# A change to a kernel

A Trainium2 kernel in raw Bass. Each change is traced through the code before it is run; then its result is given, and at the end why.

## The inputs

From the reference program:

~~~python
D_MODEL = 1024
BATCH = 1
SEQ = 512
DEPTH = 2
N_A_LAYERS = DEPTH // 2
N_B_LAYERS = DEPTH - N_A_LAYERS
PLE_DIM = 256
D_FF = 4 * D_MODEL
NORM_EPS = 1e-6
RWKV_HEAD = 64
RWKV_HEADS = D_MODEL // RWKV_HEAD
DECAY_LORA = max(32, int(round(D_MODEL ** 0.5 * 1.8 / 32)) * 32)
AAA_LORA = max(32, int(round(D_MODEL ** 0.5 * 1.8 / 32)) * 32)
GATE_LORA = max(32, int(round(0.6 * D_MODEL ** 0.8 / 32)) * 32)
GN_EPS = 64e-5
DIFF_HEAD = 64
DIFF_HEADS = D_MODEL // (2 * DIFF_HEAD)
DIFF_QK = DIFF_HEADS * 2 * DIFF_HEAD
DIFF_V = DIFF_HEADS * 2 * DIFF_HEAD
Q_BLOCK = 128
N_BUCKETS = 32
MAX_DIST = 128
kernel_name = "yoco_rwkv7_diffattn_hybrid"
_drawn_inputs = setup_inputs
def setup_inputs(seed: int = 0) -> dict:
    key = jax.random.key(seed)
    ks = iter(jax.random.split(key, 40))
    nrm = lambda shape, s: jax.random.normal(next(ks), shape, jnp.float32) * s
    uni = lambda shape, lo, hi: jax.random.uniform(next(ks), shape, jnp.float32, lo, hi)
    D, NA, NB = D_MODEL, N_A_LAYERS, N_B_LAYERS
    return {
        "x": nrm((BATCH, SEQ, D), 1.0),
        "p": nrm((DEPTH, BATCH, SEQ, PLE_DIM), 1.0),
        "norm_g": 1.0 + nrm((DEPTH, 3, D), 0.05),
        "mlp_w1": nrm((DEPTH, D, D_FF), D ** -0.5),
        "mlp_w2": nrm((DEPTH, D_FF, D), D_FF ** -0.5),
        "ple_w_up": nrm((DEPTH, PLE_DIM, D), PLE_DIM ** -0.5),
        "ple_w_gate": nrm((DEPTH, D, D), D ** -0.5),
        "rwkv_mix": uni((NA, 6, D), 0.0, 1.0),
        "rwkv_w_rkvo": nrm((NA, 4, D, D), D ** -0.5),
        "rwkv_w0": uni((NA, D), -4.0, 1.0),
        "rwkv_w1": nrm((NA, D, DECAY_LORA), D ** -0.5),
        "rwkv_w2": nrm((NA, DECAY_LORA, D), 0.5 * DECAY_LORA ** -0.5),
        "rwkv_a0": nrm((NA, D), 0.1),
        "rwkv_a1": nrm((NA, D, AAA_LORA), D ** -0.5),
        "rwkv_a2": nrm((NA, AAA_LORA, D), AAA_LORA ** -0.5),
        "rwkv_g1": nrm((NA, D, GATE_LORA), D ** -0.5),
        "rwkv_g2": nrm((NA, GATE_LORA, D), GATE_LORA ** -0.5),
        "rwkv_k_k": 0.85 + nrm((NA, D), 0.05),
        "rwkv_k_a": 1.0 + nrm((NA, D), 0.05),
        "rwkv_r_k": nrm((NA, RWKV_HEADS, RWKV_HEAD), 0.1),
        "rwkv_ln_w": 1.0 + nrm((NA, D), 0.05),
        "rwkv_ln_b": nrm((NA, D), 0.02),
        "kv_norm_g": 1.0 + nrm((D,), 0.05),
        "w_k_shared": nrm((D, DIFF_QK), D ** -0.5),
        "w_v_shared": nrm((D, DIFF_V), D ** -0.5),
        "k_norm_g": 1.0 + nrm((DIFF_HEAD,), 0.05),
        "diff_w_q": nrm((NB, D, DIFF_QK), D ** -0.5),
        "diff_q_norm_g": 1.0 + nrm((NB, DIFF_HEAD), 0.05),
        "diff_lam": nrm((NB, 4, DIFF_HEAD), 0.1),
        "diff_subln_g": 1.0 + nrm((NB, 2 * DIFF_HEAD), 0.05),
        "diff_w_o": nrm((NB, DIFF_V, D), DIFF_V ** -0.5),
        "rel_bias": nrm((N_BUCKETS, DIFF_HEADS), 0.5),
    }
def setup_inputs(seed=0):
    import zlib
    import numpy as np
    out = dict(_drawn_inputs(seed))
    spreads = {}
    factors = {'rwkv_w1': 2.931,
     'rwkv_w2': 2.918,
     'rwkv_a0': 2.71,
     'rwkv_k_k': 4.864,
     'rwkv_ln_b': 4.792,
     'kv_norm_g': 2.918,
     'k_norm_g': 5.953,
     'diff_q_norm_g': 5.622,
     'diff_lam': 7.351,
     'diff_subln_g': 3.316}
    for name, (base, spread) in spreads.items():
        noise = np.random.default_rng([zlib.crc32(name.encode()), seed]).standard_normal(out[name].shape)
        drawn = base * np.exp(spread * noise) if base else spread * noise
        out[name] = __import__('jax').numpy.asarray(drawn.astype(out[name].dtype))
    for name, factor in factors.items():
        out[name] = (out[name] * factor).astype(out[name].dtype)
    return out
~~~

## The kernel

This version passes the check below. Parts that the changes do not touch are left out, as marked.

~~~python
import math
from contextlib import ExitStack
import numpy as np
import concourse.bass as bass
from concourse import mybir
F32 = mybir.dt.float32
F32R = mybir.dt.float32r
ALU = mybir.AluOpType
ACT = mybir.ActivationFunctionType
AX = mybir.AxisListType
P = 128
D = 1024
S = 512
CT = D // P
# ... lines 15 to 18 left out
CH = 64
QUAD = 4
NQ = CT * S // (CH * QUAD)
BL = 32
HALF = NQ // 2
# ... lines 24 to 30 left out
NV = 20
# ... lines 32 to 34 left out
C_EVEN = C_QUAR + BL
C_ODD = C_EVEN + BL // 2
C_DGA = C_ODD + BL // 2
C_DGB = C_DGA + BL
C_TRS = C_DGB + BL
C_EX2 = C_TRS + 2 * CH
C_SEG = C_EX2 + P
C_END = C_SEG + S
C_CEN = C_END
# ... lines 44 to 47 left out
def shape_constants():
# ... lines 49 to 53 left out
    c[:, C_QUAR:C_QUAR + BL] = ((i[:, None] % BL) == np.arange(BL)[None, :]) & ((i // BL) % 2 == 1)[:, None]
    c[:, C_EVEN:C_ODD] = ((i // BL) % 2 == 0)[:, None]
    c[:, C_ODD:C_DGA] = ((i // BL) % 2 == 1)[:, None]
    upper = (i % BL)[:, None] < np.arange(BL)[None, :]
    c[:, C_DGA:C_DGA + BL] = upper & ((i // BL) % 2 == 0)[:, None]
    c[:, C_DGB:C_DGB + BL] = upper & ((i // BL) % 2 == 1)[:, None]
# ... lines 60 to 90 left out
N_W1, N_A1, N_G1, N_WA2, N_K, N_R, N_V, N_G2, N_WO = 0, 1, 2, 3, 4, 8, 12, 16, 17
# ... lines 92 to 95 left out
def trunk(nc, x, p, norm_g, mlp_w1, mlp_w2, ple_w_up, ple_w_gate, rwkv_mix, rwkv_w_rkvo, rwkv_w0, rwkv_w1,
# ... lines 97 to 101 left out
    with ctx:
# ... lines 103 to 105 left out
        def at(name, offset, shape, dtype=F32):
            size = int(np.prod(shape[1:])) * 4
            assert offset + size <= slab_bytes, (name, offset, size)
            return nc.alloc_sbuf_tensor_at(name, shape, dtype, offset=base + offset)
        W_RAW, W_HI, W_LO, XH, XL, XX = 0, 16384, 32768, 49152, 65536, 81920
        ST, HIDH, HIDL, RSTD, TMP, CST = 98816, 180736, 186880, 193024, 195072, 203264
        wraw = at("wraw", W_RAW, [P, 2, 2048])
        whi = at("whi", W_HI, [P, 2, 2048], F32R)
        wlo = at("wlo", W_LO, [P, 2, 2048], F32R)
        xh = at("xh", XH, [P, CT, S], F32R)
        xl = at("xl", XL, [P, CT, S], F32R)
        X = at("X", XX, [P, CT, S + 4])
        lora_h = at("lora_h", HIDH, [P, 3, S], F32R)
        lora_l = at("lora_l", HIDL, [P, 3, S], F32R)
        rate_h = at("rate_h", ST + 2 * 16384 + 4 * 2048, [P, S], F32R)
        rate_l = at("rate_l", ST + 2 * 16384 + 5 * 2048, [P, S], F32R)
        rstd = at("rstd", RSTD, [P, S])
        tmp = at("tmp", TMP, [P, 4, S])
# ... lines 124 to 129 stand in the diff
        gC = small[:, 20:84]
        eps_n, eps_g, eps_0 = small[:, 84:85], small[:, 85:86], small[:, 86:87]
        lamf = small[:, 87:88]
        st_n, st_l, st_r = (small[:, 116 + 6 * k:122 + 6 * k] for k in range(3))
        lamw = small[:, 108:112]
        subg = small[:, 160:161]
        qk_gain = small[:, 161:162]
        one_col = small[:, 162:178]
        St = at("St", ST, [P, 5, CT, S])
        LW, R_, K_, A_, V_ = range(5)
        xtok = at("xtok", ST + 2 * 16384, [P, TT, D])
        vrows = at("vrows", ST + 3 * 16384, [NV, D])
# ... lines 142 to 149 left out
        KV = [at(f"KV{k}", o, [P, QUAD, 4 * CH]) for k, o in enumerate((W_HI, W_LO + 8192, W_HI + 5120, W_LO + 13312))]
        TiT = [at(f"TiT{k}", o, [P, QUAD, CH]) for k, o in enumerate((W_HI + 4096, W_LO + 12288))]
        NB = HALF * QUAD
        inv_t = at("inv_t", W_RAW, [P, BL, BL])
        inv_p = at("inv_p", W_RAW + 12288, [P, 256])
        inv_d = [at("inv_d0", W_RAW + 4096, [P, NB, BL]), at("inv_d1", W_LO + 34816, [P, NB, BL])]
        inv_dt = [at("inv_dt0", W_RAW + 8192, [P, NB, BL]), at("inv_dt1", W_LO + 38912, [P, NB, BL])]
        inv_s = [at("inv_s0", TMP + 4096, [P, NB, BL]), inv_dt[1]]
        NL = [at("NL0", XX, [P, NB, P]), at("NL1", W_LO + 18432, [P, NB, P])]
        REST = W_LO + 43008
        Xc = at("Xc", REST, [P, QUAD, CH])
# ... lines 161 to 183 left out
        pb = [ctx.enter_context(nc.psum_tensor(f"pb{i}", [P, S], F32)) for i in range(8)]
        ident = cst[:, C_ID:C_ID + P]
        even, odd = cst[:, C_EVEN:C_EVEN + 1], cst[:, C_ODD:C_ODD + 1]
        ex2 = cst[:, C_EX2:C_EX2 + P]
        bones = cst[:, C_BONES:C_BONES + P]
        ones = cst[:, C_ONES:C_ONES + P]
        tri = cst[:, None, C_TRS:C_TRS + 2 * CH].to_broadcast([P, QUAD, 2 * CH])
        dg_a = cst[:, None, C_DGA:C_DGA + BL].to_broadcast([P, NB, BL])
        dg_b = cst[:, None, C_DGB:C_DGB + BL].to_broadcast([P, NB, BL])
        tri_r = cst[:, None, C_TRS + CH:C_TRS + 2 * CH].to_broadcast([P, QUAD, CH])
        names = """gnc_in raw0 raw1 w_hi w_lo pe_step cst_in cst2_in x_in0 x_in1 x_in2 x_in3 rows_in hrows_in x2_in p_in lam_in hot_in
            rel_in bvec_out strip_in out_st x_tr x_sq x_rt x_rs x_dg dx par_tr par_ev small_set gains lam_s lam_e
# ... lines 196 to 202 stand in the diff
            hid_f hid_hi hid_rdy sq_rdy p_tr p_hi p_rdy sig upd far_row bv_mm bv_ev
            qk_sq qk_ps qk_rt qk_rs qk_n q_ps v_tr v_ev s_mm lg pexp rec scaled at_rdy at_tr at_ev o_mm o_cp o_sq o_ps o_rt o_rs ob_ps o_f
            fin_tr fin_ev""".split()
        sem = {n: ctx.enter_context(nc.semaphore(n)) for n in names}
        s = type("Sems", (), sem)
        s.x_in = [sem[f"x_in{t}"] for t in range(TT)]
        s.vz, s.vb, s.z_mm, s.z_ev, s.u_mm, s.u_ev, s.grown, s.h_ev, s.y_mm, s.y_ev = (
            (sem[n + "0"], sem[n + "1"])
            for n in ("vz", "vb", "z_mm", "z_ev", "u_mm", "u_ev", "grown", "h_ev", "y_mm", "y_ev"))
        def vec(c, v):
            return PV[:, c, v:v + 1]
# ... lines 214 to 217 left out
        ROWS = (slice(0, HD), slice(HD, P))
        SWAP = (slice(HD, P), slice(0, HD))
        def units_of(q):
            return QUAD * (q // HALF), slice((q % HALF) * CH, (q % HALF + 1) * CH)
        def pair_of(x, i, k):
            return QUAD * (k // HALF) + 2 * x + i
# ... lines 224 to 229 left out
        def batch(b):
            q = b // 2 * 2
            return QUAD * (q // HALF) + 2 * (b % 2), slice((q % HALF) * CH, (q % HALF + 2) * CH)
        def b_rows(q, h):
            n0 = QUAD * (q % HALF)
            return NL[q // HALF][ROWS[h], n0:n0 + QUAD, 0:CH]
# ... lines 236 to 242 left out
        def _(sp):
            for t in range(TT):
                sp.dma_start(xtok[:, t, :], x[0, t * P:(t + 1) * P, :]).then_inc(s.x_in[t], 16)
            raw = (s.raw0, s.raw1)
            def slot_free(n):
                sp.wait_ge(s.w_lo, n - 1)
            def load(n, par, parts):
                for dst, src in parts:
                    sp.dma_start(dst, src).then_inc(raw[par], 16)
# ... lines 252 to 265 left out
            def square(w, n0):
                with sp.Fori(0, 2) as i:
                    for h in range(2):
                        sp.wait_ge(s.w_lo, n0 + 2 * i + h - 1)
                        v = block_rows(w, 2 * i + h)
                        for q in range(2):
                            sp.dma_start(cols(wraw[:, (n0 + h) % 2, :], 256)[:, 4 * q:4 * q + 4, :],
                                         v[:, 4 * q:4 * q + 4, :]).then_inc(raw[(n0 + h) % 2], 16)
            def mlp(layer, n0):
                for half in range(2):
                    m0 = n0 + 16 * half
                    with sp.Fori(0, 4) as i:
                        for h in range(2):
                            sp.wait_ge(s.w_lo, m0 + 2 * i + h - 1)
                            v = block_rows(mlp_w1[layer], 8 * half + 2 * i + h)
                            for q in range(2):
                                sp.dma_start(cols(wraw[:, (m0 + h) % 2, :], 256)[:, 4 * q:4 * q + 4, :],
                                             v[:, 4 * q:4 * q + 4, :]).then_inc(raw[(m0 + h) % 2], 16)
                    m0 += 8
                    with sp.Fori(0, 4) as i:
                        for h in range(2):
                            sp.wait_ge(s.w_lo, m0 + 2 * i + h - 1)
                            rows = mlp_w2[layer][half * 2048 + h * 1024:half * 2048 + (h + 1) * 1024, :]
                            v = block_rows(rows, i)
                            for q in range(2):
                                sp.dma_start(cols(wraw[:, (m0 + h) % 2, :], 256)[:, 4 * q:4 * q + 4, :],
                                             v[:, 4 * q:4 * q + 4, :]).then_inc(raw[(m0 + h) % 2], 16)
                    if half == 0:
                        sp.wait_ge(s.hid_rdy, 32 * layer + 16)
                        sp.dma_start(ptok[:, :, :], p[layer, 0].rearrange("(t p) d -> p t d", p=P)).then_inc(s.p_in, 16)
            def up(layer, n):
                slot_free(n)
                v = ple_w_up[layer].rearrange("(k p) n -> p k n", p=P)
                dst = cols(wraw[:, n % 2, :], 1024, 2)
                load(n, n % 2, [(dst[:, k:k + 1, :], v[:, k:k + 1, :]) for k in range(2)])
# ... lines 301 to 307 stand in the diff
            for t in range(TT):
                sp.dma_start(xtok2[:, t, :], x[0, t * P:(t + 1) * P, :]).then_inc(s.x2_in, 16)
            sp.wait_ge(s.inv_d, 4)
            sp.wait_ge(s.t5_mm, HALF)
            sp.wait_ge(s.tdg, HALF)
            slot_free(N_G2)
            load(N_G2, 0, [(r0[:, 0:1024], rwkv_g2[0][0:128, :]), (r0[:, 1024:2048], rwkv_g2[0][32:160, :])])
            square(rwkv_w_rkvo[0, 3], N_WO)
            mlp(0, L_MLP[0])
            up(0, L_MLP[0] + 32)
            square(ple_w_gate[0], L_MLP[0] + 33)
            square(w_k_shared, N_KS)
            sp.wait_ge(s.bv_ev, 2)
            sp.dma_start(bias_rows, bvec[:, :]).then_inc(s.bvec_out, 16)
            sp.wait_ge(s.bvec_out, 16)
            for h in range(8):
                src = bass.AP(bias_rows.tensor, 640 * h, [[1, P], [1, S]])
                sp.dma_start(strip[:, h, :], src).then_inc(s.strip_in, 16)
# ... lines 326 to 331 left out
            for c in range(CT // 2):
                sp.wait_ge(s.fin_ev, 2 * (c + 1))
                sp.dma_start(out[0].rearrange("(t p) d -> p t d", p=P)[:, :, 256 * c:256 * (c + 1)],
                             OT[:, :, 256 * c:256 * (c + 1)]).then_inc(s.out_st, 16)
            sp.wait_ge(s.out_st, 16 * (CT // 2))
        @block.gpsimd
        def _(pool):
# ... lines 339 to 344 left out
            pool.dma_start(cst[:, C_QUAR:C_END], consts[:, C_QUAR:C_END]).then_inc(s.cst2_in, 16)
            def low(n, par, rng, first):
# ... lines 347 to 349 left out
                if rng.stop == 2048:
                    front = slice(0, 1024)
                    pool.tensor_tensor(wlo[:, par, front], wraw[:, par, front], whi[:, par, front].bitcast(F32),
                                       ALU.subtract)
                    rng = slice(1024, 2048)
                pool.tensor_tensor(wlo[:, par, rng], wraw[:, par, rng], whi[:, par, rng].bitcast(F32),
                                   ALU.subtract).then_inc(s.w_lo, 1)
            low(0, 0, slice(0, 1024), True)
            for k in range(CT):
                pool.wait_ge(s.h_ready, k + 1)
                if k == 0:
                    pool.wait_ge(s.x_edge, 1)
                pool.tensor_tensor(St[:, V_, k, :], X[:, k, 3:3 + S], X[:, k, 4:4 + S], ALU.subtract).then_inc(s.dx, 1)
            low(1, 1, slice(0, 1024), True)
            low(2, 0, slice(0, 2048), False)
            low(3, 1, slice(0, 1024), False)
            def lows(n0, n1):
                assert (n1 - n0) % 2 == 0
                with pool.Fori(0, (n1 - n0) // 2) as i:
                    for h in range(2):
                        low(n0 + 2 * i + h, (n0 + h) % 2, slice(0, 2048), False)
            lows(N_K, N_V + 4)
# ... lines 372 to 377 stand in the diff
                    pool.wait_ge(s.u_mm[1], q - 1)
                pool.tensor_scalar(TiT[q % 2][:, :, 0:BL], inv_dt[q // HALF][:, QUAD * (q % HALF):QUAD * (q % HALF + 1), :],
                                   even, even, ALU.mult, ALU.mult).then_inc(s.tdg, 1)
            def lower_mask(q):
                pool.wait_ge(s.inv_d, 2 * (q // HALF) + 1)
                part = inv_d[q // HALF][:, QUAD * (q % HALF):QUAD * (q % HALF + 1), :]
                pool.tensor_scalar(part, part, even, even, ALU.mult, ALU.mult).then_inc(s.lo_ev, 1)
            def mask_answers(q):
                pool.wait_ge(s.nl_raw, q + 1)
                lrb = NL[q // HALF][:, QUAD * (q % HALF):QUAD * (q % HALF + 1), CH:P]
                pool.tensor_tensor(lrb, lrb, tri_r, ALU.mult).then_inc(s.nl_mask, 1)
            for q in range(NQ):
# ... lines 390 to 392 left out
            for k in range(2):
                pool.wait_ge(s.y_mm[k], NQ - 1)
            low(N_G2, 0, slice(0, 2048), False)
            for k in range(2):
                pool.wait_ge(s.y_mm[k], NQ)
            low(N_WO, 1, slice(0, 2048), False)
            lows(N_WO + 1, L_MLP[0] + 31)
            low(L_MLP[0] + 31, 0, slice(0, 2048), False)
            low(L_MLP[0] + 32, 1, slice(0, 2048), False)
# ... lines 402 to 418 left out
            low(L_MLP[1] + 32, 0, slice(0, 2048), False)
            lows(L_MLP[1] + 33, N_ALL)
        @block.tensor
        def _(pe):
# ... lines 423 to 434 left out
            for c in range(CT):
                if c == 1:
                    pe.wait_ge(s.rows_in, 160)
                    for k in range(CT):
                        pe.transpose(pb[7][:, k * NV:(k + 1) * NV], vrows[:, k * P:(k + 1) * P], ident[0:NV, 0:NV])
                    pe.wait_ge(s.hrows_in, 80)
                    pe.transpose(pb[7][:, CT * NV:CT * NV + 3], hrows[:, :], ident[0:3, 0:3]).then_inc(s.par_tr, 1)
# ... lines 442 to 452 left out
            def dense_block(n, par, pair, width=2, x_base=None, hook=None, rows=None):
                pe.wait_ge(s.w_lo, n + 1)
# ... lines 455 to 468 left out
            pe.wait_ge(s.w_lo, 4)
            pe.wait_ge(s.lora_rdy, 4)
            for g in range(8):
                if g == 0:
                    pe.wait_ge(s.dense_a, 2)
                elif g == 1:
# ... lines 475 to 491 left out
            def kk_spread(c):
                def f():
# ... lines 494 to 496 left out
                    r = slice(32 * (c % 4), 32 * (c % 4) + 32)
                    mm(pb[(6, 7, 4)[c % 3]][:, :], ex2[r, :], rstd[r, :], start=True, stop=True).then_inc(s.kb_ps, 1)
                return f
            def b_score(q):
                def f():
                    c0, t = units_of(q)
                    if q == 0:
                        pe.wait_ge(s.prep, QUAD)
                        pe.wait_ge(s.dense_v, QUAD)
# ... lines 506 to 509 left out
                    if 3 <= q < HALF:
                        pe.wait_ge(s.nl_raw, q - 2)
                    if HALF <= q < HALF + 2:
                        pe.wait_ge(s.nl_raw, HALF)
                    if q == HALF + 2:
                        pe.wait_ge(s.dense_a, 36)
                    if q >= HALF + 4:
                        pe.wait_ge(s.nl_raw, q - 3)
                    for u in range(QUAD):
                        for r in (slice(0, HD), slice(HD, P)):
                            ins = mm(pb[score_bank(q)][r, u * P:(u + 1) * P], St[r, A_, c0 + u, t], St[r, LW:R_ + 1, c0 + u, t],
                                     start=True, stop=True)
                    ins.then_inc(s.bs_mm, 1)
                return f
            def two_scores(q):
                def f():
                    b_score(q)()
                    b_score(q + 1)()
                return f
# ... lines 529 to 535 stand in the diff
                elif t < 6:
                    pe.wait_ge(s.dense_a, 20 + 2 * (t - 1))
                elif t < 10:
                    pe.wait_ge(s.dense_v, 2 * (t - 5))
                else:
                    pe.wait_ge(s.dense_a, 28 + 2 * (t - 9))
                dense_block(N_K + t, t % 2, 1 - t % 2, 2, {0: X_K, 4: X_R, 8: X_V}.get(t),
                            hooks.get(t))
            pe.wait_ge(s.prep, CT)
            pe.wait_ge(s.dense_v, 8)
            def unit(h):
                return ident[ROWS[h], ROWS[h]]
            def kv_turn(b):
                c, t = batch(b)
                if b:
                    pe.wait_ge(s.kv_ev, b)
                else:
                    pe.wait_ge(s.nl_raw, HALF)
# ... lines 554 to 556 left out
                ins.then_inc(s.kv_mm, 1)
            def k_score(q, u):
                c0, t = units_of(q)
                if u == 0:
                    if q:
                        pe.wait_ge(s.ll_ev, q)
# ... lines 563 to 567 left out
                if u == QUAD - 1:
                    ins.then_inc(s.ks_mm, 1)
            def b_turn(q):
                c0 = QUAD * (q // HALF)
                t = slice((q % HALF) * CH, (q % HALF + 2) * CH)
                if q:
                    pe.wait_ge(s.bt_ev, q)
                else:
                    pe.wait_ge(s.nl_raw, NQ)
                for u in range(QUAD):
                    ins = pe.transpose(pb[FB][:, u * P:(u + 1) * P], St[:, A_, c0 + u, t], ident)
                ins.then_inc(s.bt_mm, 1)
            def lower_times(q, u):
                hf, n0 = q // HALF, QUAD * (q % HALF)
                if u == 0:
                    pe.wait_ge(s.lo_ev, q + 1)
                    if q:
                        pe.wait_ge(s.tt_ev, q)
                    else:
                        pe.wait_ge(s.nl_raw, NQ)
                for h in range(2):
                    r = ROWS[h]
                    ins = mm(pb[FI][ROWS[h], u * BL:(u + 1) * BL], NL[hf][r, n0 + u, 0:CH], inv_d[hf][r, n0 + u, :],
                             start=True, stop=True)
                if u == QUAD - 1:
                    ins.then_inc(s.x5_mm, 1)
            def corner(q, u):
                hf, n0 = q // HALF, QUAD * (q % HALF)
                if u == 0:
                    pe.wait_ge(s.xb_ev, q + 1)
                    pe.wait_ge(s.inv_d, 2 * hf + 2)
                    if q == 0:
                        pe.wait_ge(s.x_unit, 1)
                for h in range(2):
                    r = ROWS[h]
                    ins = mm(pb[FI][ROWS[h], P + u * BL:P + (u + 1) * BL], Xc[r, u, :], inv_dt[hf][r, n0 + u, :],
                             start=True, stop=True)
                if u == QUAD - 1:
                    ins.then_inc(s.t5_mm, 1)
# ... lines 607 to 614 left out
            def value_z(x, k, i):
                if i == 0:
                    pe.wait_ge(s.kv_ev, 2 * (k // 2) + x + 1)
                    pe.wait_ge(s.ll_ev, k + 1)
# ... lines 619 to 670 left out
            def solve(x, k, i):
                if i == 0:
                    pe.wait_ge(s.z_ev[x], k + 1)
                    pe.wait_ge(s.tt_ev, k + 1)
# ... lines 675 to 680 left out
            def answer_y(x, k, i):
                if i == 0:
                    pe.wait_ge(s.u_ev[x], k + 1)
                    pe.wait_ge(s.nl_mask, k + 1)
                    pe.wait_ge(s.bt_ev, k + 1)
                    pe.wait_ge(s.vb[x], k + 1)
                n = QUAD * (k % HALF) + 2 * x + i
                for h in range(2):
                    r = ROWS[h]
                    ins = mm(y_part(x, i, r), Us[x][r, i, :], NL[k // HALF][r, n, CH:P], start=False, stop=True, skip_group_check=True)
                if i and k % HALF == HALF - 1:
                    ins.then_inc(s.y_mm[x], 1)
            def answer_h(x, k, i):
                if k % HALF < HALF - 1:
                    n = QUAD * (k % HALF) + 2 * x + i
                    for h in range(2):
                        r = ROWS[h]
                        ins = mm(h_part(x, i, r), NL[k // HALF][r, n, 0:CH], Us[x][r, i, :], start=False, stop=True,
# ... lines 699 to 701 left out
            def spin(bank, n):
                mm(pb[bank][:, 0:n], ident, cst[:, 0:n], start=True, stop=True)
            def spin_with_inverse():
                for j in range(24, BL - 1):
                    pe.wait_ge(s.inv_lk, 5 + 2 * j)
                    spin(0, 256)
                for i in range(2):
                    spin(0, 384)
                    spin(0, 384)
                    pe.wait_ge(s.inv_d, i + 1)
            for q in range(10, NQ):
                b_score(q)()
            kv_turn(0)
            for u in range(QUAD):
# ... lines 716 to 719 left out
            for u in range(QUAD):
# ... lines 721 to 726 left out
            for u in range(QUAD):
                corner(0, u)
            for u in range(QUAD):
                k_score(1, u)
            for k in range(NQ):
                inner, ahead = k + 1 < NQ, k + 2 < NQ
# ... lines 733 to 754 left out
                if inner:
                    for u in range(QUAD):
# ... lines 757 to 787 left out
            pe.wait_ge(s.kv_ev, NQ)
            spin(F1, 384)
            spin(F1, 384)
            answer_y(1, NQ - 1, 0)
            answer_y(1, NQ - 1, 1)
            def centred(c):
# ... lines 794 to 797 left out
                pe.wait_ge(s.y_ev[c % QUAD // 2], HALF * (c // QUAD) + HALF)
# ... lines 799 to 808 left out
            for x in range(2):
                pe.wait_ge(s.u_ev[x], NQ)
                pe.wait_ge(s.y_ev[x], NQ)
            pe.wait_ge(s.kv_ev, NQ)
            pe.wait_ge(s.ll_ev, NQ)
            pe.wait_ge(s.bt_ev, NQ)
            pe.wait_ge(s.tt_ev, NQ)
# ... lines 816 to 823 left out
            pe.wait_ge(s.w_lo, N_G2 + 1)
# ... lines 825 to 854 left out
            def mlp(layer, n0, x_base, ev0):
                for half in range(2):
# ... lines 857 to 874 left out
                    with pe.Fori(0, 2) as i:
                        for g in range(2):
                            pe.wait_ge(s.dense_v, e + 2 * (2 * i + g) - 2)
                            for kb in range(2):
                                n = m0 + 4 * i + 2 * g + kb
                                par = (m0 + kb) % 2
                                pe.wait_ge(s.w_lo, n + 1)
# ... lines 882 to 895 left out
            def ple(layer, n, x_base, ev_a, ev0):
                pe.wait_ge(s.w_lo, n + 1)
# ... lines 898 to 931 left out
            def q_spread(i):
# ... lines 933 to 935 left out
                r = slice(32 * (i - 12), 32 * (i - 12) + 32)
# ... lines 937 to 962 left out
            def scores(i):
# ... lines 964 to 969 left out
                for cmp in range(2):
                    r = slice(HD * cmp, HD * cmp + HD)
# ... lines 972 to 992 left out
            def head_rstd(h):
                if h >= 4:
                    pe.wait_ge(s.o_f, h - 3)
                mm(pb[4 + h % 4][:, :], ident[:, h:h + 1].to_broadcast([P, P]), rstd[:, :], start=True, stop=True)\
# ... lines 997 to 1036 left out
        def _(act):
            A = act.activation
            raw = (s.raw0, s.raw1)
            act.dma_start(cst[:, 0:C_QUAR], consts[:, 0:C_QUAR]).then_inc(s.cst_in, 16)
# ... lines 1041 to 1047 left out
            def high(n, par, rng=slice(0, 2048), first=False):
# ... lines 1049 to 1071 left out
            high(0, 0, slice(0, 1024), True)
            act.wait_ge(s.par_ev, 1)
            for c in range(CT):
                act.wait_ge(s.x_tr, c + 1)
                A(X[:, c, 4:4 + S], pb[c][:, :], ACT.Copy, scale=vec(c, V_N00)).then_inc(s.h_ready, 1)
                if c == 3:
                    high(1, 1, slice(0, 1024), True)
# ... lines 1079 to 1094 left out
            high(3, 1, slice(0, 1024))
            act.wait_ge(s.dense_a, 2)
            for dst, r, z in ((lora_h[:, 0, :], slice(0, 64), slice(64, 128)), (rate_h[:, :], slice(64, 128), slice(0, 64))):
# ... lines 1098 to 1134 left out
                    act.wait_ge(s.prep, c - 1)
                A((prep_a, prep_b)[c % 2][:, :], St[:, R_, c, :], ACT.Exp, scale=KAPPA).then_inc(s.exps, 1)
                A(gC[:, c * 8:(c + 1) * 8], St[:, R_, c, CH - 1:S:CH], ACT.Exp, scale=-KAPPA).then_inc(s.exps, 1)
                act.wait_ge(s.exps, 3 * c + 2)
                A(St[:, R_, c, :], St[:, R_, c, :], ACT.Exp, scale=-KAPPA).then_inc(s.exps, 1)
            def raw_scores(q):
                act.wait_ge(s.bs_mm, q + 1)
                A(NL[q // HALF][:, QUAD * (q % HALF):QUAD * (q % HALF + 1), :].rearrange("p u t -> p (u t)"),
                  pb[score_bank(q)][:, :], ACT.Copy).then_inc(s.nl_raw, 1)
            for t in range(12):
                n = N_K + t
                if t == 9:
# ... lines 1147 to 1155 stand in the diff
                    mixes(4, 8 * (N_K + 3))
                if t == 7:
                    mixes(5, 8 * (N_R + 3))
                if t < 4 or t >= 8:
                    kind, c = (K_, 2 * t) if t < 4 else (V_, 2 * (t - 8))
                    act.wait_ge(s.pe_step, 8 * (n + 1))
                    for m in range(2):
                        A(St[:, kind, c + m, :], pb[2 * (1 - t % 2) + m][:, :], ACT.Copy).then_inc(s.dense_a, 1)
                if t < 4:
                    kk_square(2 * t)
                    kk_square(2 * t + 1)
                if n + 2 < N_G2:
# ... lines 1168 to 1175 left out
                elif t == 4:
                    decays(2)
                    decays(3)
                elif t == 5:
# ... lines 1180 to 1182 left out
                elif t == 6:
# ... lines 1184 to 1187 left out
            def kv_taken(b):
                if b >= NQ:
                    return
                q, x = b // 2 * 2, b % 2
                act.wait_ge(s.kv_mm, b + 1)
# ... lines 1193 to 1200 left out
                ins.then_inc(s.kv_ev, 1)
            def b_taken(q):
                if q < HALF:
                    act.wait_ge(s.bt_mm, q // 2 + 1)
                    act.wait_ge(s.x5_mm, q + 1)
                    act.wait_ge(s.inv_ld, 1)
                    A(b_rows(q, 0), b_turned(q, 0), ACT.Copy)
                    A(b_rows(q, 1), b_turned(q, 1), ACT.Copy).then_inc(s.bt_ev, 1)
            def lower_taken(q):
                if q < HALF:
                    act.wait_ge(s.x5_mm, q + 1)
                    if q:
                        act.wait_ge(s.t5_mm, q)
                    A(Xc[:, :, 0:BL], pb[FI][:, 0:P].rearrange("p (u t) -> p u t", t=BL), ACT.Copy, scale=odd).then_inc(s.xb_ev, 1)
            def corner_taken(q):
                if q < HALF:
                    act.wait_ge(s.t5_mm, q + 1)
                    if q >= 2:
                        act.wait_ge(s.u_mm[1], q - 1)
                    A(TiT[q % 2][:, :, BL:CH], pb[FI][:, P:2 * P].rearrange("p (u t) -> p u t", t=BL), ACT.Copy)\
                        .then_inc(s.tt_ev, 1)
# ... lines 1222 to 1250 left out
            for q in range(HALF + 2, NQ):
# ... lines 1252 to 1257 left out
            for k in range(NQ):
# ... lines 1259 to 1269 left out
                if k == NQ - 1:
                    for x in range(2):
                        act.wait_ge(s.y_mm[x], NQ - 1)
                    high(N_G2, 0)
            take_y(1, NQ - 1)
# ... lines 1275 to 1405 left out
            for b in range(4):
# ... lines 1407 to 1410 left out
                elif b < 3:
# ... lines 1412 to 1465 left out
        def _(dve):
            link = Link(dve, s.vec_link)
            tt, stt, ts = dve.tensor_tensor, dve.scalar_tensor_tensor, dve.tensor_scalar
# ... lines 1469 to 1483 left out
            dve.tensor_copy(PV[:, :, :], pb[7][:, 0:CT * NV].rearrange("p (c v) -> p c v", v=NV)).then_inc(s.par_ev, 1)
            dve.tensor_copy(hv[:, 0:3], pb[7][:, CT * NV:CT * NV + 3]).then_inc(s.par_ev, 1)
            dve.wait_ge(s.par_ev, 2)
            link(ts(omka, PV[:, :, V_KA], -1.0, 1.0, ALU.mult, ALU.add))
# ... lines 1488 to 1492 left out
            def low(k, src, n):
                dve.wait_ge(s.x_hi, n + 1)
                tt(xl[:, k, :], src, xh[:, k, :].bitcast(F32), ALU.subtract).then_inc(s.x_ready, 1)
            def mixes(i, mix):
                ahead = 2 if i != 4 else 1
                def mixed(k):
# ... lines 1499 to 1502 left out
                    stt(tmp[:, mix_place(i, k), :], St[:, V_, k, :], vec(k, V_MIX + mix), X[:, k, 4:4 + S], ALU.mult, ALU.add)\
# ... lines 1504 to 1511 left out
            def lora_low(dst, high, src, r):
                z = slice(64, 128) if r == slice(0, 64) else slice(0, r.start)
                tt(dst[r], src[r], high[r].bitcast(F32), ALU.subtract).then_inc(s.lora_rdy, 1)
# ... lines 1515 to 1518 left out
            link(tt(lrow[:, 0:2, :], lrow[:, 0:4:2, :], lrow[:, 1:4:2, :], ALU.mult))
            dve.tensor_reduce(lamw[:, 0:2], lrow[:, 0:2, :], AX.X, ALU.add).then_inc(s.lam_s, 1)
            dve.wait_ge(s.lam_e, 1)
            link(tt(lamf, lamw[:, 2:3], lamw[:, 3:4], ALU.subtract))
            link(ts(lamf, lamf, LAMBDA_INIT, None, ALU.add))
# ... lines 1524 to 1526 left out
            lora_low(lora_l[:, 0, :], lora_h[:, 0, :], rstd[:, :], slice(0, 64))
            lora_low(rate_l[:, :], rate_h[:, :], rstd[:, :], slice(64, 128))
            dve.wait_ge(s.lora_hi, 5)
            lora_low(lora_l[:, 1, :], lora_h[:, 1, :], St[:, K_, 0, :], slice(0, 128))
            dve.wait_ge(s.lora_hi, 7)
            lora_low(lora_l[:, 2, :], lora_h[:, 2, :], St[:, K_, 1, :], slice(96, 128))
            mixes(3, MIX_K)
            def log_decays(c):
# ... lines 1535 to 1539 left out
                dve.tensor_tensor_scan(St[:, R_, c, :], cst[:, C_SEG:C_SEG + S], St[:, LW, c, :], 0.0, ALU.mult, ALU.add)\
# ... lines 1541 to 1544 left out
                tt((prep_a, prep_b)[c % 2][:, :], St[:, R_, c, :], St[:, LW, c, :], ALU.subtract).then_inc(s.g_cum, 1)
# ... lines 1546 to 1549 left out
            def prep(c):
# ... lines 1551 to 1561 left out
                link.mark(ts(pa, a, vec(c, V_KA), omka[:, c:c + 1], ALU.mult, ALU.add))
# ... lines 1563 to 1565 left out
                link.mark(tt(k, k, pa, ALU.mult))
                link(tt(a, a, kn, ALU.mult))
                dve.wait_ge(s.exps, 3 * c + 3)
                link.mark(tt(a, a, inv, ALU.mult))
                tt(k, k, inv, ALU.mult).then_inc(s.prep, 1)
            def r_tiles(b):
                dve.wait_ge(s.pe_step, 8 * (N_R + b + 1))
                for m in range(2):
                    c = 2 * b + m
                    dve.wait_ge(s.exps, 3 * c + 3)
                    tt(St[:, R_, c, :], St[:, R_, c, :], pb[2 * (1 - b % 2) + m][:, :], ALU.mult).then_inc(s.dense_v, 1)
# ... lines 1577 to 1584 left out
            prep(3)
            kk_invert(1)
            r_tiles(1)
            prep(4)
            prep(5)
            r_tiles(2)
            mixes(5, MIX_V)
            r_tiles(3)
            prep(6)
            prep(7)
            dve.wait_ge(s.prep, 8)
            dve.wait_ge(s.vec_link, link.n)
# ... lines 1597 to 1613 stand in the diff
            def inverse_set(hf):
                lk(dve.tensor_copy(inv_t[:, :, :], inv_d[hf][:, :, :]))
                lk(dve.memset(inv_t[:, :, :].rearrange("p t c -> p (t c)")[:, 0:BL * BL:BL + 1], 1.0))
            def inverse_step(hf, j):
                n = BL - 1 - j
                prod = inv_p[:, 0:n * j].rearrange("p (t c) -> p t c", c=j)
# ... lines 1620 to 1640 stand in the diff
                dve.wait_ge(s.ks_mm, q + 1)
                if q >= 4:
                    dve.wait_ge(s.vb[0], q - 3)
                    dve.wait_ge(s.vb[1], q - 3)
                tt(KV[q % 4][:, :, :].rearrange("p u (b t) -> p u b t", t=CH)[:, :, 0:3:2, :],
                   pb[F2][:, :].rearrange("p (u b t) -> p u b t", b=2, t=CH), tri.rearrange("p u (b t) -> p u b t", t=CH), ALU.mult)\
                    .then_inc(s.ll_ev, 1)
            def lower_taken(q):
                if HALF <= q < NQ:
                    dve.wait_ge(s.x5_mm, q + 1)
                    dve.wait_ge(s.t5_mm, q)
                    ts(Xc[:, :, 0:BL], pb[FI][:, 0:P].rearrange("p (u t) -> p u t", t=BL), odd, None, ALU.mult).then_inc(s.xb_ev, 1)
            def corner_taken(q):
                if HALF <= q < NQ:
                    dve.wait_ge(s.t5_mm, q + 1)
                    dve.wait_ge(s.u_mm[1], q - 1)
                    dve.tensor_copy(TiT[q % 2][:, :, BL:CH], pb[FI][:, P:2 * P].rearrange("p (u t) -> p u t", t=BL))\
                        .then_inc(s.tt_ev, 1)
            def b_taken(q):
                if HALF <= q < NQ:
                    dve.wait_ge(s.bt_mm, q // 2 + 1)
                    dve.wait_ge(s.x5_mm, q + 1)
                    dve.tensor_copy(b_rows(q, 0), b_turned(q, 0))
                    dve.tensor_copy(b_rows(q, 1), b_turned(q, 1)).then_inc(s.bt_ev, 1)
            def state(x, k):
# ... lines 1666 to 1669 left out
                g = gC[:, c:c + 9:8, None].to_broadcast([P, 2, CH])
                increment = pb[HY[x]][:, 0:2 * P].rearrange("p (i t) -> p i t", t=P)[:, :, 0:CH]
                new = Hs[x][:, (k + 1) % 2, :, :]
                if k % HALF == 0:
                    tt(new, increment, g, ALU.mult).then_inc(s.grown[x], 1)
                else:
                    tt(Hg[x][:, :, :], increment, Hs[x][:, k % 2, :, :], ALU.add).then_inc(s.grown[x], 1)
                    dve.wait_ge(s.grown[x], states(k))
                    tt(new, Hg[x][:, :, :], g, ALU.mult).then_inc(s.h_ev[x], 1)
            def bonus_product(c):
                if c == 0:
                    dve.wait_ge(s.kv_mm, NQ)
# ... lines 1682 to 1685 left out
            def bonus_sum(c):
                if c + 1 < CT:
                    bonus_product(c + 1)
                dve.wait_ge(s.bon_ps, c + 1)
                if c == 0:
                    dve.wait_ge(s.kv_mm, NQ)
                tt(St[:, V_, c, :], St[:, V_, c, :], pb[4 + c % 2][:, :], ALU.mult).then_inc(s.bon_v, 1)
            for i in range(4):
                block_pieces(0, i)
            inverse_set(0)
            dve.wait_ge(s.w_lo, N_V + 4)
            for j in range(1, BL - 1):
                inverse_step(0, j)
# ... lines 1699 to 1707 stand in the diff
                    state(1, k - 1)
                    inverse_late(4 * k - 4)
                    inverse_late(4 * k - 3)
                else:
                    block_pieces(1, 3)
                lower_taken(k + 1)
                b_taken(k + 1)
                state(0, k)
                if k:
                    inverse_late(4 * k - 2)
                else:
                    inverse_set(1)
# ... lines 1720 to 1723 left out
                if k == NQ - 1:
# ... lines 1725 to 1733 left out
            for c in range(CT):
# ... lines 1735 to 1739 left out
                link(stt(t, t, vec(c, V_LNB), St[:, V_, c, :], ALU.add, ALU.add))
# ... lines 1741 to 1744 left out
                tt(tmp[:, 2 + c % 2, :], t, pb[6 + c % 2][:, :], ALU.mult).then_inc(s.y_fin, 1)
# ... lines 1746 to 1754 left out
            def add_square(slot):
# ... lines 1756 to 1760 left out
                tt(tmp[:, 3, :], tmp[:, 3, :], tmp[:, slot, :], ALU.add).then_inc(s.acc, 1)
            def residual(c, b, sem=s.dense_v, old=None):
                tt(X[:, c, 0:S], X[:, c, 0:S] if old is None else old, b, ALU.add).then_inc(sem, 1)
# ... lines 1764 to 1781 left out
            def mlp(layer, n0, ev0, gain, base):
                for half in range(2):
# ... lines 1784 to 1786 left out
                    with dve.Fori(0, 4) as i:
                        for h in range(2):
                            done = 4 * i + 2 * h
                            dve.wait_ge(s.pe_step, 8 * (m0 + 2 * i + h + 1))
                            for m in range(2):
                                tt(tmp[:, m, :], pb[2 * h + m][:, :], rstd[:, :], ALU.mult).then_inc(s.dense_v, 1)
# ... lines 1793 to 1797 left out
                            for m in range(2):
                                dve.wait_ge(s.hid_hi, h0 + done + m + 1)
                                tt(hid_l[:, bass.ds(done + m, 1), :], tmp[:, 2 + m:3 + m, :],
# ... lines 1801 to 1803 left out
                    if half == 1:
                        for k in range(2):
                            dve.wait_ge(s.p_hi, 2 * layer + k + 1)
                            tt(lora_l[:, k, :], pb[5 + k][:, :], lora_h[:, k, :].bitcast(F32), ALU.subtract).then_inc(s.p_rdy, 1)
# ... lines 1808 to 1820 left out
            def ple(layer, n, ni):
# ... lines 1822 to 1826 left out
                for b in range(4):
# ... lines 1828 to 1833 left out
                    for m in range(2):
                        tt(tmp[:, m, :], pb[2 * (b % 2) + m][:, :], rstd[:, :], ALU.mult).then_inc(s.dense_v, 1)
                    for m in range(2):
# ... lines 1837 to 1839 left out
                        link(tt(tmp[:, m, :], tmp[:, m, :], UP[:, c, :], ALU.mult))
# ... lines 1841 to 1854 left out
            def head_norm(i):
# ... lines 1856 to 1860 left out
                else:
                    tt(QT[:, i % 8, :], q_raw(i), tmp[:, i % 2, :], ALU.mult).then_inc(s.qk_n, 1)
            def last_q(i):
                dve.wait_ge(s.q_ps, i - 12 + 1)
                tt(QT[:, i % 8, :], q_raw(i), pb[7 - i % 2][:, :], ALU.mult).then_inc(s.qk_n, 1)
            def times_rstd(n, b, dsts, sem=s.dense_v):
                dve.wait_ge(s.pe_step, 8 * (n + 1))
                for m in range(2):
                    tt(dsts[m], pb[2 * (b % 2) + m][:, :], rstd[:, :], ALU.mult).then_inc(sem, 1)
# ... lines 1870 to 1874 left out
            for b in range(4):
# ... lines 1876 to 1881 left out
                for m in range(2):
                    tt(tmp[:, 2 + m, :], pb[2 * (b % 2) + m][:, :], rstd[:, :], ALU.mult).then_inc(s.dense_v, 1)
            splits(V_N10, X_Q)
            for b in range(4):
                if b == 0:
                    dve.wait_ge(s.v_tr, 8)
                elif b < 3:
# ... lines 1889 to 1893 left out
            def logits(i):
# ... lines 1895 to 1899 left out
                for m in range(2):
                    k = 2 * (i % 3) + m
                    dve.wait_ge(s.s_mm, 2 * i + m + 1)
                    dve.tensor_tensor_reduce(out=Lg[i % 3][:, m, 0:w], in0=pb[2 * (i % 2) + m][:, 0:w], in1=bias,
                                             scale=-1.0, scalar=3.0e38, op0=ALU.add, op1=ALU.min,
# ... lines 1905 to 1969 left out
~~~

## The check

Each version is built for the chip and then run in the instruction-level simulator with its race detector on. The run must end, and the outputs must be finite and agree with the reference within bounds. A version can fail by a data race, a semaphore race, a deadlock, NaN or inf, wrong values, a read of memory that it has not written, or a refusal by the build. The simulator fills memory that was never written with NaN and refuses most reads of bytes that still belong to an earlier tile.

## Change 1, to the kernel above

~~~diff
--- before.py
+++ after.py
@@ -124,6 +124,7 @@
         cst = at("cst", CST, [P, C_END])
         PV = at("PV", CST + 4 * C_END, [P, CT, NV])
         small = at("small", CST + 4 * C_END + 4 * CT * NV, [P, 224])
+        upper = at("upper", CST + 4 * C_END + 4 * CT * NV + 896, [P, BL])
         x_ss, x_rms = small[:, 4:8], small[:, 112:116]
         hv = small[:, 0:4]
         omka = small[:, 12:20]
@@ -196,7 +197,7 @@
             h_ready x_edge mix_b x_hi x_ready acc norm_ps norm_rt dense_a dense_v act_link vec_link pool_link
             lora_hi lora_rdy g_cum dec exps kk_sq kk_ps kk_rt kk_rs kb_ps kn prep
             bs_mm nl_raw nl_mask inv_ld inv_lk inv_d tdg
-            x_unit kv_mm kv_ev bt_mm bt_ev lo_ev vz0 vz1 vb0 vb1 ks_mm ll_ev x5_mm xb_ev t5_mm tt_ev
+            x_unit kv_mm kv_ev bt_mm bt_ev lo_ev blk up_rdy vz0 vz1 vb0 vb1 ks_mm ll_ev x5_mm xb_ev t5_mm tt_ev
             z_mm0 z_mm1 z_ev0 z_ev1 u_mm0 u_mm1 u_ev0 u_ev1 grown0 grown1 h_ev0 h_ev1
             y_mm0 y_mm1 y_ev0 y_ev1
             mu_mm yc_rdy gn_sq gn_ps gn_rt gn_rs rows_0 rb_ps pr_rdy bon_ps bon_v y_fin x2_tr x2_cp
@@ -301,7 +302,7 @@
             square(rwkv_w_rkvo[0, 1], N_K)
             square(rwkv_w_rkvo[0, 0], N_R)
             square(rwkv_w_rkvo[0, 2], N_V)
-            sp.wait_ge(s.bt_mm, NQ // 2)
+            sp.wait_ge(s.bt_mm, HALF // 2)
             sp.dma_start(gn_c[:, :], consts[:, C_CEN:C_HOT]).then_inc(s.gnc_in, 16)
             for k in range(2):
                 sp.wait_ge(s.y_mm[k], HALF)
@@ -372,6 +373,16 @@
             link = Link(pool, s.pool_link)
             pool.wait_ge(s.pe_step, 8 * N_G2)
             pool.tensor_copy(Xc[:, :, BL:CH], cst[:, None, C_QUAR:C_QUAR + BL].to_broadcast([P, QUAD, BL])).then_inc(s.x_unit, 1)
+            pool.tensor_tensor(upper[:, :], cst[:, C_DGA:C_DGA + BL], cst[:, C_DGB:C_DGB + BL], ALU.add).then_inc(s.up_rdy, 1)
+            def late_blocks(q):
+                pool.wait_ge(s.nl_raw, q + 1)
+                n = slice(QUAD * (q % HALF), QUAD * (q % HALF + 1))
+                for g in range(4):
+                    r = slice(BL * g, BL * (g + 1))
+                    ins = pool.tensor_copy(inv_s[1][r, n, :], NL[1][r, n, BL * (g % 2):BL * (g % 2 + 1)])
+                ins.then_inc(s.blk, 1)
+            for q in range(HALF, NQ):
+                late_blocks(q)
             def even_blocks(q):
                 pool.wait_ge(s.inv_d, 2 * (q // HALF) + 2)
                 if q >= 2:
@@ -529,7 +540,7 @@
             hooks = {1: {3: kk_total(0), 4: kk_total(1)}, 2: {3: kk_total(2), 4: kk_total(3)},
                      3: {3: kk_total(4), 4: kk_total(5)}, 4: {3: kk_total(6), 4: kk_total(7), 5: kk_spread(0), 6: kk_spread(1), 7: kk_spread(2)},
                      5: {5: kk_spread(3)}, 6: {6: kk_spread(4), 7: kk_spread(5)}, 7: {1: kk_spread(6)}, 8: {4: kk_spread(7)},
-                     9: {1: two_scores(0), 5: two_scores(2)}, 10: {1: two_scores(4), 5: two_scores(6)}, 11: {5: two_scores(8)}}
+                     9: {1: two_scores(0), 3: two_scores(2), 5: two_scores(4), 7: two_scores(6)}, 11: {5: two_scores(8)}}
             for t in range(12):
                 if t < 2:
                     pe.wait_ge(s.dense_a, 18 + 2 * t)
@@ -1147,9 +1158,8 @@
                     act.wait_ge(s.prep, QUAD)
                     act.wait_ge(s.dense_v, QUAD)
                     act.wait_ge(s.x_ready, X_V + CT)
-                if 9 <= t < 11:
-                    q = 4 * (t - 9)
-                    for m in range(q, q + 4):
+                if t == 9:
+                    for m in range(HALF):
                         raw_scores(m)
                 if t == 3:
                     kk_root(0)
@@ -1597,17 +1607,20 @@
             lk = Link(dve, s.inv_lk)
             def block_pieces(hf, i):
                 if i == 0:
-                    dve.wait_ge(s.nl_raw, HALF * (hf + 1))
-                    if hf == 0:
-                        dve.wait_ge(s.w_lo, N_V + 3)
+                    dve.wait_ge(s.nl_raw, HALF)
+                    dve.wait_ge(s.w_lo, N_V + 3)
                     lk.mark(tt(inv_s[hf][:, :, :], NL[hf][:, :, 0:BL], dg_a, ALU.mult))
                 elif i == 1:
                     lk(tt(inv_d[hf][:, :, :], NL[hf][:, :, BL:CH], dg_b, ALU.mult))
                 elif i == 2:
+                    blocks = inv_t[:, :, :].rearrange("p t b -> p b t")
                     if hf:
+                        dve.wait_ge(s.blk, HALF)
+                        dve.wait_ge(s.up_rdy, 1)
                         dve.wait_ge(s.inv_d, 2)
-                    tt(inv_t[:, :, :].rearrange("p t b -> p b t"), inv_s[hf][:, :, :], inv_d[hf][:, :, :], ALU.add)\
-                        .then_inc(s.inv_ld, 1)
+                        tt(blocks, inv_s[hf][:, :, :], upper[:, None, :].to_broadcast([P, NB, BL]), ALU.mult).then_inc(s.inv_ld, 1)
+                    else:
+                        tt(blocks, inv_s[hf][:, :, :], inv_d[hf][:, :, :], ALU.add).then_inc(s.inv_ld, 1)
                     dve.wait_ge(s.inv_ld, hf + 1)
                 else:
                     lk(dve.transpose(inv_d[hf][:, :, :].rearrange("p t s -> p (t s)"), inv_t[:, :, :].rearrange("p t b -> p (t b)")))
@@ -1620,21 +1633,21 @@
                 lk(tt(prod, inv_d[hf][:, j + 1:BL, j:j + 1].to_broadcast([P, n, j]),
                       inv_t[:, j:j + 1, 0:j].to_broadcast([P, n, j]), ALU.mult))
                 lk(tt(inv_t[:, j + 1:BL, 0:j], inv_t[:, j + 1:BL, 0:j], prod, ALU.add))
-            def inverse_out(hf, i):
+            def inverse_out(hf, i, a=0, b=BL):
                 if i == 0:
-                    dve.transpose(inv_d[hf][:, :, :].rearrange("p b s -> p s b"), inv_t[:, :, :].rearrange("p t s -> p s t"))\
-                        .then_inc(s.inv_d, 1)
+                    ins = dve.transpose(inv_d[hf][:, :, a:b].rearrange("p b s -> p s b"), inv_t[:, :, a:b].rearrange("p t s -> p s t"))
                 else:
-                    dve.transpose(inv_dt[hf][:, :, :].rearrange("p b t -> p t b"), inv_t[:, :, :]).then_inc(s.inv_d, 1)
+                    ins = dve.transpose(inv_dt[hf][:, :, a:b].rearrange("p b t -> p t b"), inv_t[:, a:b, :])
+                if b == BL:
+                    ins.then_inc(s.inv_d, 1)
             LATE = ((1, 2, 3, 4), (5, 6), (7, 8)) + tuple((j,) for j in range(9, 23)) + ((23, 24), (25, 26), (27, 28, 29, 30))
             def inverse_late(i):
                 if i < len(LATE):
                     for j in LATE[i]:
                         inverse_step(1, j)
-                elif i == len(LATE):
-                    inverse_out(1, 0)
-                elif i == len(LATE) + 1:
-                    inverse_out(1, 1)
+                elif i < len(LATE) + 4:
+                    n = i - len(LATE)
+                    inverse_out(1, n // 2, n % 2 * 16, n % 2 * 16 + 16)
             def local_scores(q):
                 if q >= NQ:
                     return
@@ -1699,9 +1712,7 @@
             inverse_out(0, 0)
             inverse_out(0, 1)
             local_scores(0)
-            block_pieces(1, 0)
             local_scores(1)
-            block_pieces(1, 1)
             block_pieces(1, 2)
             for k in range(NQ):
                 if k:
~~~

### Trace

1. The hunks in order.
- a. New SBUF tensor `upper` [P, BL], placed 896 bytes after the start of `small`.
- b. New semaphores `blk`, `up_rdy`.
- c. SP: the `gn_c` load waits `bt_mm >= HALF // 2` = 4 instead of `NQ // 2` = 8.
- d. Pool: writes `upper` = dg_a + dg_b masks (`up_rdy`), then `late_blocks(8..15)` copies NL[1] into `inv_s[1]` (`nl_raw`, `blk`).
- e. PE hooks: scores 0..7 all inside t = 9 (hooks 1, 3, 5, 7); t = 10 loses its hooks.
- f. ACT: `raw_scores(0..7)` all at t == 9.
- g. DVE `block_pieces`: i == 0 waits for hf = 0 only; i == 2 with hf = 1 multiplies `inv_s[1]` by `upper`.
- h. `inverse_out` takes a range a:b; `inverse_late` issues four half transposes.
- i. `block_pieces(1, 0)` and `(1, 1)` removed.

2. Constants. NQ = 8·512/(64·4) = 16, HALF = 8, NB = 32, BL = 32, N_V + 3 = 15, N_G2 = 16. len(LATE) = 3 + 14 + 3 = 20.

3. Hunks a, b. `small` is 224·4 = 896 bytes, so `upper` follows it directly and takes 128 bytes. CST = 203264 is near the end of the slab, but C_ID..C_QUAR and `slab_bytes` are left out, so the total cannot be formed; the assert in `at` cannot be tested. The printed names list has about 135 entries; two more stay under the 256 on the core, of which some are reserved.

4. Hunk c. What does `gn_c` overwrite? Its placement is left out. `b_turn` increments `bt_mm` once per call and `b_taken` waits `q // 2 + 1`, so calls cover q = 0, 2, .., 14 and the count reaches 8. `b_turn(q)` reads `St[:, A_, c0 + u, t]` with c0 = 0 for q < 8 and c0 = 4 for q >= 8. Of the reads by `b_turn`, the value 4 covers only those of A_ tiles 0..3. `kv_turn`, `k_score` and `b_score(8..15)` also read St. If `gn_c` lies in A_ tiles 0..3 the weaker wait suffices, since those scores precede on PE; if it reaches tiles 4..7, the DMA write is unordered against `b_turn(8..14)`. The deciding line is left out. This stays an open risk of a race.

5. Hunk d, `upper`. Pool reads `cst[:, C_DGA:...]`, loaded by Pool's own DMA onto `cst2_in`. The preceding `tensor_copy(Xc[:, :, BL:CH], cst[:, None, C_QUAR:...])` reads the same DMA's range. The wait on `cst2_in` is not printed. The first reader of `upper` is DVE after `dve.wait_ge(s.up_rdy, 1)`, which closes that edge. The masks are disjoint by partition quadrant parity, so their sum is the strict upper triangle on every partition.

6. Hunk d, `late_blocks`. q = 8: waits `nl_raw >= 9`, n = 0:4. q = 15: waits 16, n = 28:32. g = 0 copies partitions 0:32 columns 0:32, g = 1 partitions 32:64 columns 32:64, and likewise g = 2, 3. That is the selection the old dg_a/dg_b products made, before the triangle. One difference: the old sum added masked zeros, the new product does not; values agree. Input and output share partitions, all in SBUF: legal for GpSimd.

7. Who used the bytes of `inv_s[1]`? It is `inv_dt[1]` at W_LO + 38912 = 71680..75776, inside `xl` (65536..81920). NL[1] is at 51200..67584, over `xh` and `xl`. `xl` is read by the dense blocks up to t = 11. Pool waits `pool.wait_ge(s.pe_step, 8 * N_G2)` = 128, the end of block 15, before these copies. DVE's writes to `xl` were waited for by PE through `x_ready`. Closed.

8. `blk` rides on the g = 3 copy only. The Trainium skill says each core serves its own 16 partitions, the GpSimd queue being per-core FIFO, and an instruction completes only when all eight cores signal, idle ones included. It warns that consecutive instructions are no barrier between cores; here no Pool copy reads another's output. Eight increments come from one engine, and DVE waits for the full 8.

9. Does Pool deadlock by waiting for `nl_raw >= 16` before its q loop? `nl_raw` 11..16 needs `b_score(10..15)`, which PE issues before `kv_turn(0)`; their waits are `dense_a >= 36` and `nl_raw >= q - 3`. PE's first need of Pool is `lo_ev` in `lower_times(0)`, which itself waits `nl_raw >= NQ`. So all raw scores precede any Pool-loop output. No cycle. `mask_answers` later rewrites columns CH:P of NL, disjoint from 0:64. DVE's `b_taken(q >= 8)` overwrites NL[1] columns 0:CH after the `blk` wait in DVE order. Closed.

10. Hunks e, f. `b_score(3..7)` waits `nl_raw >= 1..5`, now within t = 9. ACT runs `raw_scores(0..7)` at the head of t = 9, before `pe_step >= 8·14`. Score 7 needs copy 4, which needs score 4: a chain without a cycle. ACT's `high` for block 13 came at t = 7, so PE's t = 9 does not need ACT past the raw scores; its `dense_v >= 8` comes from DVE. Whether hook 7 fires lies in omitted lines; hooks 7 at t = 4 and t = 6 show that it does. NL[0] lies in X, whose last reader `mixes(5)` is covered by `x_ready >= X_V + CT`. Highs for blocks 14 and 15: block 15's follows at t = 9 after the copies, and DVE waits `w_lo >= 15`, unaffected. Scores 4..7 need `prep`, `dense_v >= 4`, waited at q = 0. `score_bank` is left out; the per-q `nl_raw` guards are unchanged, and t = 9 uses banks 0, 1 where t = 10 used 2, 3. Scores 0..3 already ran beside banks 0, 1, and q >= 3 reuses with period 3.

11. Hunks g, i, removed waits. `nl_raw >= 16` is replaced by `blk >= 8`. The `lk` links after the old i = 1 vanish; the new product reads Pool's data only. The write of `inv_t` waits `inv_d >= 2` for the earlier transposes. Does the `inv_lk` count matter? PE waits `5 + 2j` for j ≤ 30, i.e. 65, reached in hf = 0: 1 + 1 + 1 + 2 + 60 = 65. Unchanged. `inv_d[1]` (67584..71680, in `xl`) is first written by `block_pieces(1, 3)`, fully, after `blk`, which follows `pe_step` 128.

12. Hunk h, schedule. i = 20 and 21 fall at k = 6 (4k−4, 4k−3), 22 at k = 6 (4k−2); 23 = 4·6−1 needs the call in omitted lines 1720–1723. LATE index 3 must have been called, so 4k−1 exists. `inv_d` reaches 3 at i = 21 and 4 at i = 23, before `lower_taken(8)` at k = 7. Pool's `lower_mask(8)` needs 3, `even_blocks(8)` 4. Does `state(0, 6)`, between 21 and 22, need `inv_d >= 4`? `corner(8)` comes with DVE's `lower_taken(8)` at k = 7, later. PE's k = 6 path is left out.

13. Hunk h, shapes. Each half has 16 outer × 32 inner, 512 elements, whole 32-blocks; output and input are [P, 16, 32] alike. The first half carries no increment, but the second follows on the same strict-FIFO DVE queue and the halves write disjoint columns. `inv_dt[1]` overwrites `inv_s[1]`, whose read was waited by `inv_ld >= 2`.

14. Weighing. No printed line shows a fault. The open risks are the weakened `bt_mm` wait against the unseen place of `gn_c`, and the unsignalled Pool copies. The riskiest new access is Pool's write into `inv_s[1]` over `xl`, closed by `pool.wait_ge(s.pe_step, 8 * N_G2)`, its reader by `dve.wait_ge(s.blk, HALF)`. The forecast is a pass, with a data race as the likeliest alternative.

Verdict before the run: it passes the check (chance of passing: 57 in 100).

### Result

The version failed with a data race.

~~~text
RaceCondition: Serialization hazard (Pool instruction with Q7 core 2 reading SBUF partitions 32-47 then Pool instruction with Q7 core 0 reading SBUF partitions 32-47): the earlier instruction is Pool instruction #51 and engine Pool is only synchronized with Pool instructions through #49 when the current instruction issues; two Q7 cores both reading, or both writing, the same 16 SBUF partitions at the same time can corrupt data and hang the Pool engine (seen on trn2 hardware). Make the Pool engine wait for the earlier instruction's completion before it issues the current one.
Earlier instruction:
I-941 :  PL TensorTensor out=[dt.float32@upper_64_set:[[32, 128], [1, 32]]] in=[dt.float32@cst_61_set+448:[[1280, 128], [1, 32]], dt.float32@cst_61_set+480:[[1280, 128], [1, 32]]] op=AluOpType.add  update:S[up_rdy]++1
Current instruction:
I-944 :  PL TensorCopy out=[dt.float32@inv_dt1_84_set+32768:[[1024, 32], [1, 128]]] in=[dt.float32@NL1_87_set+131104:[[4096, 32], [128, 4], [1, 32]]] 
~~~

## Trying a fix

The earlier instruction, #51 or I-941, is the 128-partition `upper` add: core 2 reads `cst` on partitions 32-47. The current one, I-944, is the g = 1 copy of `late_blocks(8)`: output offset 32768 = 32·1024 and input offset 131104 = 32·4096 + 32. It starts at partition 32, so core 0 reads 32-47. Pool is synchronized only through #49, and `nl_raw >= 9` says nothing of #51. The added copies set this off. The cores need a completion wait between the two mappings, so `up_rdy >= 1` goes before the copies. The way back has the same slip: later masks with 128 partitions follow g = 1, 2, 3 copies, so `blk >= HALF` goes after the loop. Copies among themselves need none: different g use disjoint partitions, equal g the same cores.

~~~diff
--- before.py
+++ after.py
@@ -382,6 +382,8 @@
                     ins = pool.tensor_copy(inv_s[1][r, n, :], NL[1][r, n, BL * (g % 2):BL * (g % 2 + 1)])
                 ins.then_inc(s.blk, 1)
+            pool.wait_ge(s.up_rdy, 1)
             for q in range(HALF, NQ):
                 late_blocks(q)
+            pool.wait_ge(s.blk, HALF)
             def even_blocks(q):
                 pool.wait_ge(s.inv_d, 2 * (q // HALF) + 2)
~~~

Completion of the add closes the reported edge, and the eighth `blk` increment closes the edge into the later masks. Both waits count increments of Pool instructions already issued, 1 and 8, so they add no cycle, and they take no space. What the first stop may have hidden remains: the `gn_c` load after `bt_mm >= 4`, whose place is left out, and the reordered scores. A pass is more likely than not. Chance of passing: 80 in 100.

The patched version passed the check.

The run confirms that the two waits clear the race, although the patched version was not run on a chip. The patch cures the fault and keeps the whole change. It gives up the overlap of the add with the first g = 0 copy, which needs no wait. The `blk` wait was not tested alone. Pool's loop body is left out, so its first mask is not printed. The waits of the printed masks at q = 0, `inv_d >= 1` or `inv_d >= 2` and `nl_raw >= 1`, can be met before the copies complete, so they do not replace the `blk` wait.

## Why change 1 failed

The deciding rule comes from the checker's message: two cores must not both read, or both write, the same 16 partitions at once, even in different tensors. In a Pool compute instruction the cores are counted from the start partition of the operand.

Before the change, the printed Pool compute instructions all started at partition 0 and spanned 128 partitions, so each block of 16 kept its core.

The trace in hindsight. Step 8 went wrong in "each core serves its own 16 partitions"; "here no Pool copy reads another's output" is true but not enough. It applied the fixed mapping to copies sliced by `r = slice(BL * g, BL * (g + 1))`, and tested only read-after-write. Step 6 had closed with "legal for GpSimd" on memory and partition match alone. That slice was reason to leave both steps open. Step 14 named "the unsignalled Pool copies" as a risk, without the cause. Its "No printed line shows a fault" was false: the 128-partition add, the copies sliced by `r` and the lack of a completion wait between them are all printed.

Step 3 miscounted: the list has 150 names, 152 after the change, not about 135; still under the 256 on the core, of which some are reserved. The other risk, `bt_mm >= HALF // 2` in step 4, did not come true: the patched version keeps that wait and passed.

To carry over. When a change adds a GpSimd instruction on a partition slice that starts above partition 0, look at every Pool compute instruction before and after it, not only the adjacent ones, that puts a different core on the same partitions. Where both read there, or both write there, check that Pool waits, directly or through a chain, for the earlier one's completion before it issues the later one, even when the tensors differ.
